# Sliding-window attention in the mixer: score, softmax and transpose path for the two key blocks, with the surrounding engine order rearranged

A Trainium2 kernel in raw Bass, reviewed for correctness before it was run.

## The reference

~~~python
import math
import jax, jax.numpy as jnp
from jax import lax
import numpy as np
D_MODEL = 1024
BATCH = 1
SEQ = 1024
DEPTH = 1
HEAD_DIM = 64
CONV_WIDTH = D_MODEL // 2
CONV_K = 3
N_Q_HEADS = (D_MODEL // 2) // HEAD_DIM
N_KV_HEADS = 2
Q_PER_KV = N_Q_HEADS // N_KV_HEADS
ATTN_WIDTH = N_Q_HEADS * HEAD_DIM
KV_WIDTH = N_KV_HEADS * HEAD_DIM
MIX_WIDTH = CONV_WIDTH + ATTN_WIDTH
IN_WIDTH = 3 * CONV_WIDTH + ATTN_WIDTH + 2 * KV_WIDTH
WINDOW = 128
BLOCK = 128
N_BUCKETS = 32
MAX_DISTANCE = 128
N_EXPERTS = 32
TOP_K = 4
D_FF = D_MODEL
SWIGLU_LIMIT = 7.0
SWIGLU_ALPHA = 1.702
MOE_BLOCK = 128
EPS = 1e-5
kernel_name = "hymba_conv_swa_sink_t5_moe_block"
def rms_norm(x, g):
    xf = x.astype(jnp.float32)
    y = xf * lax.rsqrt(jnp.mean(xf * xf, axis=-1, keepdims=True) + EPS)
    return (y * g.astype(jnp.float32)).astype(x.dtype)
def t5_bucket(rel):
    n = jnp.maximum(rel, 0)
    max_exact = N_BUCKETS // 2
    nf = jnp.maximum(n, 1).astype(jnp.float32)
    large = max_exact + (jnp.log(nf / max_exact) / math.log(MAX_DISTANCE / max_exact)
                         * (N_BUCKETS - max_exact)).astype(jnp.int32)
    large = jnp.minimum(large, N_BUCKETS - 1)
    return jnp.where(n < max_exact, n, large)
def causal_short_conv(u, conv_w):
    S = u.shape[1]
    up = jnp.pad(u, ((0, 0), (CONV_K - 1, 0), (0, 0)))
    y = conv_w[CONV_K - 1] * up[:, CONV_K - 1:CONV_K - 1 + S]
    for j in range(CONV_K - 1):
        y = y + conv_w[j] * up[:, j:j + S]
    return y
def sliding_window_attention(q, k, v, sinks, rel_bias):
    B, S = q.shape[0], q.shape[1]
    nb = S // BLOCK
    qb = q.reshape(B, nb, BLOCK, N_KV_HEADS, Q_PER_KV, HEAD_DIM)
    def with_prev(t):
        tb = t.reshape(B, nb, BLOCK, N_KV_HEADS, HEAD_DIM)
        prev = jnp.pad(tb[:, :-1], ((0, 0), (1, 0), (0, 0), (0, 0), (0, 0)))
        return jnp.concatenate([prev, tb], axis=2)
    kw, vw = with_prev(k), with_prev(v)
    scores = jnp.einsum('bnqkgd,bnskd->bnkgqs', qb, kw,
                        preferred_element_type=jnp.float32) * (HEAD_DIM ** -0.5)
    qi = jnp.arange(BLOCK, dtype=jnp.int32)
    kj = jnp.arange(2 * BLOCK, dtype=jnp.int32)
    rel = qi[:, None] + BLOCK - kj[None, :]
    bias = rel_bias.astype(jnp.float32)[t5_bucket(rel)]
    bias = jnp.transpose(bias, (2, 0, 1)).reshape(N_KV_HEADS, Q_PER_KV, BLOCK, 2 * BLOCK)
    in_window = (rel >= 0) & (rel < WINDOW)
    key_pos = jnp.arange(nb, dtype=jnp.int32)[:, None] * BLOCK - BLOCK + kj[None, :]
    mask = in_window[None] & (key_pos >= 0)[:, None, :]
    logits = jnp.where(mask[None, :, None, None], scores + bias[None, None], -jnp.inf)
    sink = sinks.astype(jnp.float32).reshape(1, 1, N_KV_HEADS, Q_PER_KV, 1, 1)
    m = jnp.maximum(jnp.max(logits, axis=-1, keepdims=True), sink)
    p = jnp.exp(logits - m)
    denom = jnp.sum(p, axis=-1, keepdims=True) + jnp.exp(sink - m)
    out = jnp.einsum('bnkgqs,bnskd->bnqkgd', (p / denom).astype(v.dtype), vw)
    return out.reshape(B, S, ATTN_WIDTH)
def clamped_swiglu(hid):
    x_glu, x_lin = hid[..., ::2], hid[..., 1::2]
    x_glu = jnp.minimum(x_glu, SWIGLU_LIMIT)
    x_lin = jnp.clip(x_lin, -SWIGLU_LIMIT, SWIGLU_LIMIT)
    return x_glu * jax.nn.sigmoid(SWIGLU_ALPHA * x_glu) * (x_lin + 1.0)
def moe_ffn(h, w_router, b_router, w1, b1, w2, b2):
    T = h.shape[0]
    logits = jnp.matmul(h, w_router, preferred_element_type=jnp.float32) + b_router.astype(jnp.float32)
    top_vals, top_idx = lax.top_k(logits, TOP_K)
    gates = jax.nn.softmax(top_vals, axis=-1)
    e_flat = top_idx.reshape(-1).astype(jnp.int32)
    tok_flat = jnp.repeat(jnp.arange(T, dtype=jnp.int32), TOP_K)
    g_flat = gates.reshape(-1)
    order = jnp.argsort(e_flat, stable=True)
    e_s, tok_s, g_s = e_flat[order], tok_flat[order], g_flat[order]
    counts = jnp.bincount(e_flat, length=N_EXPERTS).astype(jnp.int32)
    starts = jnp.cumsum(counts) - counts
    padded = (counts + MOE_BLOCK - 1) // MOE_BLOCK * MOE_BLOCK
    pad_ends = jnp.cumsum(padded)
    pad_starts = pad_ends - padded
    dest = pad_starts[e_s] + (jnp.arange(T * TOP_K, dtype=jnp.int32) - starts[e_s])
    n_blocks = -(-(T * TOP_K + N_EXPERTS * MOE_BLOCK) // MOE_BLOCK)
    n_slots = n_blocks * MOE_BLOCK
    slot_tok = jnp.zeros((n_slots,), jnp.int32).at[dest].set(tok_s)
    slot_gate = jnp.zeros((n_slots,), jnp.float32).at[dest].set(g_s)
    block_start = jnp.arange(n_blocks, dtype=jnp.int32) * MOE_BLOCK
    block_expert = jnp.minimum(jnp.searchsorted(pad_ends, block_start, side='right'),
                               N_EXPERTS - 1).astype(jnp.int32)
    def expert_block(args):
        toks, gts, e = args
        xb = h[toks]
        hid = xb @ w1[e] + b1[e]
        yb = clamped_swiglu(hid) @ w2[e] + b2[e]
        return yb * gts[:, None].astype(yb.dtype)
    y_slots = lax.map(expert_block, (slot_tok.reshape(n_blocks, MOE_BLOCK),
                                     slot_gate.reshape(n_blocks, MOE_BLOCK), block_expert))
    y_slots = y_slots.reshape(n_slots, h.shape[-1])
    return jnp.zeros_like(h).at[slot_tok].add(y_slots.astype(h.dtype))
def setup_inputs(seed: int = 0) -> dict:
    key = jax.random.key(seed)
    ks = jax.random.split(key, 20)
    f32 = jnp.float32
    nrm = lambda k, shape, s: jax.random.normal(k, shape, f32) * s
    return {
        "x": nrm(ks[0], (BATCH, SEQ, D_MODEL), 1.0),
        "norm_mix": 1.0 + nrm(ks[1], (DEPTH, D_MODEL), 0.02),
        "w_in": nrm(ks[2], (DEPTH, D_MODEL, IN_WIDTH), D_MODEL ** -0.5),
        "b_in": nrm(ks[3], (DEPTH, IN_WIDTH), 0.02),
        "conv_w": nrm(ks[4], (DEPTH, CONV_K, CONV_WIDTH), CONV_K ** -0.5),
        "q_norm": 1.0 + nrm(ks[5], (DEPTH, HEAD_DIM), 0.02),
        "k_norm": 1.0 + nrm(ks[6], (DEPTH, HEAD_DIM), 0.02),
        "sinks": nrm(ks[7], (DEPTH, N_Q_HEADS), 1.0),
        "rel_bias": nrm(ks[8], (N_BUCKETS, N_Q_HEADS), 0.1),
        "out_norm_conv": 1.0 + nrm(ks[9], (DEPTH, CONV_WIDTH), 0.02),
        "out_norm_attn": 1.0 + nrm(ks[10], (DEPTH, ATTN_WIDTH), 0.02),
        "w_out": nrm(ks[11], (DEPTH, MIX_WIDTH, D_MODEL), MIX_WIDTH ** -0.5),
        "b_out": nrm(ks[12], (DEPTH, D_MODEL), 0.02),
        "norm_ffn": 1.0 + nrm(ks[13], (DEPTH, D_MODEL), 0.02),
        "w_router": nrm(ks[14], (DEPTH, D_MODEL, N_EXPERTS), D_MODEL ** -0.5),
        "b_router": nrm(ks[15], (DEPTH, N_EXPERTS), 0.01),
        "w1": nrm(ks[16], (DEPTH, N_EXPERTS, D_MODEL, 2 * D_FF), D_MODEL ** -0.5),
        "b1": nrm(ks[17], (DEPTH, N_EXPERTS, 2 * D_FF), 0.02),
        "w2": nrm(ks[18], (DEPTH, N_EXPERTS, D_FF, D_MODEL), D_FF ** -0.5),
        "b2": nrm(ks[19], (DEPTH, N_EXPERTS, D_MODEL), 0.02),
    }
def reference(x, norm_mix, w_in, b_in, conv_w, q_norm, k_norm, sinks, rel_bias,
              out_norm_conv, out_norm_attn, w_out, b_out, norm_ffn,
              w_router, b_router, w1, b1, w2, b2):
    B, S, D = x.shape
    cuts = [CONV_WIDTH, 2 * CONV_WIDTH, 3 * CONV_WIDTH, 3 * CONV_WIDTH + ATTN_WIDTH,
            3 * CONV_WIDTH + ATTN_WIDTH + KV_WIDTH]
    for l in range(DEPTH):
        h = rms_norm(x, norm_mix[l])
        proj = h @ w_in[l] + b_in[l]
        b_gate, c_gate, u, q, k, v = jnp.split(proj, cuts, axis=-1)
        y_conv = b_gate * causal_short_conv(c_gate * u, conv_w[l])
        q = rms_norm(q.reshape(B, S, N_Q_HEADS, HEAD_DIM), q_norm[l])
        k = rms_norm(k.reshape(B, S, N_KV_HEADS, HEAD_DIM), k_norm[l])
        v = v.reshape(B, S, N_KV_HEADS, HEAD_DIM)
        y_attn = sliding_window_attention(q, k, v, sinks[l], rel_bias)
        mix = jnp.concatenate([rms_norm(y_conv, out_norm_conv[l]),
                               rms_norm(y_attn, out_norm_attn[l])], axis=-1)
        x = x + mix @ w_out[l] + b_out[l]
        h2 = rms_norm(x, norm_ffn[l]).reshape(B * S, D)
        x = x + moe_ffn(h2, w_router[l], b_router[l], w1[l], b1[l], w2[l], b2[l]).reshape(B, S, D)
    return x
_drawn_inputs = setup_inputs
def setup_inputs(seed=0):
    import zlib
    import numpy as np
    out = dict(_drawn_inputs(seed))
    spreads = {}
    factors = {'sinks': 5.325, 'b1': 6.852, 'b2': 7.921}
    for name, (base, spread) in spreads.items():
        noise = np.random.default_rng([zlib.crc32(name.encode()), seed]).standard_normal(out[name].shape)
        drawn = base * np.exp(spread * noise) if base else spread * noise
        out[name] = __import__('jax').numpy.asarray(drawn.astype(out[name].dtype))
    for name, factor in factors.items():
        out[name] = (out[name] * factor).astype(out[name].dtype)
    return out
~~~

## The kernel before

This version passed the check below.

Parts that the change does not touch are left out, as marked.

~~~python
from contextlib import ExitStack
import numpy as np
import concourse.bass as bass
from concourse import mybir
ALU = mybir.AluOpType
ACT = mybir.ActivationFunctionType
F32 = mybir.dt.float32
BF16 = mybir.dt.bfloat16
I32 = mybir.dt.int32
U32 = mybir.dt.uint32
AX_X = mybir.AxisListType.X
P = 128
D = 1024
S = 1024
NB = S // P
KD = D // P
CW = 512
CC = CW // P
HD = 64
NH = 8
HALF = NH // 2
NKV = 2
AW = NH * HD
KVW = NKV * HD
QKV0 = 3 * CW
IN_W = 3 * CW + AW + 2 * KVW
NBUCKET = 32
MAX_DISTANCE = 128
NE = 32
TOP_K = 4
LIMIT = 7.0
ALPHA = 1.702
EPS = 1e-5
MASKED = -1e30
CAP = 256
SIZE_STEP = 8
SIZES = tuple(range(P, 209, SIZE_STEP)) + (CAP,)
TILE = 32
TILES = 3
SLIM = TILES * TILE
PIECES = 12
P1 = 8
LOADS = PIECES // 2
PW = 256
LW = 2 * PW
W1_LOADS = P1 // 2
Q = 32
RING = 6
REL_W = 384
C_ID, C_TRI, C_IOTA, C_ONES, C_E, C_PART, C_TOK, C_HOT = 0, 128, 256, 512, 640, 672, 673, 721
C_STACK = 689
C_MASK = C_HOT + REL_W
C_FLIP = C_MASK + REL_W
C_W = C_FLIP + P
# ... lines 55 to 101 left out
def mixer(nc, x_rows, out_rows, h2_rows, rel_rows, norm_mix, w_in, b_in, conv_w, q_norm, k_norm, sinks,
# ... lines 103 to 105 left out
    with ExitStack() as ctx:
        def sb(name, shape, dt=F32):
            return ctx.enter_context(nc.sbuf_tensor(name, shape, dt))
        def ps(name, shape):
            return ctx.enter_context(nc.psum_tensor(name, shape, F32))
        all_sems = []
        def sem(name):
            all_sems.append(ctx.enter_context(nc.semaphore(name)))
# ... lines 114 to 155 left out
        conv_t = sb("conv_t", [P, 3, P])
        conv_y = sb("conv_y", [P, CC, P])
        conv_sq = sb("conv_sq", [P, CC, P])
        conv_s = sb("conv_s", [P, CC, P])
        probs = sb("probs", [P, NH, 2 * P])
        pT = sb("pT", [P, 2, 2, HALF * P])
        attn_ss = sb("attn_ss", [P, P])
        attnT = sb("attnT", [P, CC, P])
        x1 = sb("x1", [P, D])
        h2 = sb("h2", [P, D])
        h2T = sb("h2T", [P, KD, P])
        small = sb("small", [P, 160])
        bias_prev = h2[:].rearrange("p (h q) -> p h q", h=NH)
# ... lines 169 to 191 left out
        ps_kv = ps("ps_kv", [P, 512])
        ps_c = ps("ps_c", [P, 2, 512])
        ps_s = ps("ps_s", [P, 2048])
        ps_heads = ps_s[:].rearrange("p (h k) -> p h k", h=NH)
        ps_route = ps_s[:, 1024:1024 + NE]
        ps_parts = ps_s[:, 1536:1536 + P]
        ps_turned = [[ps_q[:], ps_kv[:]], [ps_s[:, 1024:1536], ps_s[:, 1536:2048]]]
        early_loaded = sem("early_loaded")
        late_loaded = sem("late_loaded")
        qkv_b_loaded = sem("qkv_b_loaded")
        qkv_w_loaded = [sem(f"qkv_w_loaded{i}") for i in range(2)]
        conv_w_loaded = [sem(f"conv_w_loaded{i}") for i in range(CC // 2)]
        out_w_loaded = sem("out_w_loaded")
# ... lines 205 to 243 left out
        biased = [event(f"biased_{i}") for i in ("first", "second")]
        bias_switched = sem("bias_switched")
        neg_ready = [event(f"neg_ready_{i}") for i in ("first", "second")]
        exped = [event(f"exped_{i}") for i in ("first", "second")]
        denom_ready = event("denom_ready_second")
        probs_ready = [event(f"probs_ready_{i}") for i in ("first", "second")]
        p_turned = [[event(f"p_turned_{i}{j}") for j in range(2)] for i in ("first", "second")]
        pT_ready = [[event(f"pT_ready_{i}{j}") for j in range(2)] for i in ("first", "second")]
        av_done = event("av_done")
        attn_squared = event("attn_squared")
        attn_joined = event("attn_joined")
        attn_summed = event("attn_summed")
        attnT_ready = event("attnT_ready")
# ... lines 257 to 310 left out
        def _(sp):
# ... lines 312 to 315 left out
            for i in range(2):
                part = slice(i * KD // 2, (i + 1) * KD // 2)
                sp.dma_start(w_in_sb[:, part, QKV0:IN_W], w_rows[:, part, QKV0:IN_W]).then_inc(qkv_w_loaded[i], 16)
            sp.dma_start(b_qkv_row[:], b_in[0, QKV0:IN_W].partition_broadcast(P)).then_inc(qkv_b_loaded, 16)
            wait(sp, x_normed, 0)
            sp.dma_start(x_in[:], x_rows[P:2 * P, :]).then_inc(x_loaded.sem, 16)
            sp.wait_ge(rel_made, 1)
            sp.dma_start(rel_rows, rel_row).then_inc(rel_stored, 16)
            def load_conv_w(pair):
                for j in range(3):
                    part = slice(j * CW + 2 * pair * P, j * CW + 2 * (pair + 1) * P)
                    sp.dma_start(w_in_sb[:, :, part], w_rows[:, :, part]).then_inc(conv_w_loaded[pair], 16)
            sp.wait_ge(rel_stored, 16)
            slanted = bass.AP(tensor=rel_rows.tensor, offset=0, ap=[[1, P], [REL_W, NH], [1, 2 * P]])
            sp.dma_start(probs[:], slanted).then_inc(bias_loaded, 16)
            for pair in range(CC // 2):
                load_conv_w(pair)
            sp.dma_start(w_out_sb[:, 0:CC, :], w_out[0, 0:CW, :].rearrange("(k p) n -> p k n", p=P)).then_inc(out_w_loaded, 16)
            for i in range(2):
                first = CW + i * AW // 2
# ... lines 336 to 339 left out
            def load_block(n, rows):
                wait(sp, x_normed, n)
                sp.dma_start(x_in[:], rows).then_inc(x_loaded.sem, 16)
            def load_residual(t):
# ... lines 344 to 351 left out
        def _(pool):
# ... lines 353 to 368 left out
            def add_taps_pool(t, c):
# ... lines 370 to 377 left out
                nc.gpsimd.tensor_tensor(conv_t[:, 2, :], conv_t[:, 1, :], conv_t[:, 0, :], ALU.add).then_inc(tapped[c].sem, 1)
            def one_block(t, more, first=False):
                pstep.n = 0
                if more:
# ... lines 382 to 384 left out
                if first:
                    wait(pool, biased[1], t)
                    nc.gpsimd.tensor_tensor(bias_all[:, :, 0:P], bias_prev[:],
                                            cst[:, C_ONES:C_ONES + P].unsqueeze(1).broadcast_to([P, NH, P]),
                                            ALU.mult).then_inc(bias_switched, 1)
                for i in range(CC - 1):
                    wait(pool, conv_out[i], t)
                wait(pool, conv_mixed, t - 1)
                nc.gpsimd.tensor_tensor(conv_s[:, 0:3, :], conv_y[:, 0:3, :], conv_g_col[:, 0:3].unsqueeze(2).broadcast_to([P, 3, P]),
                                        ALU.mult).then_inc(conv_scaled.sem, 1)
                add_taps_pool(t, 3)
                wait(pool, conv_out[3], t)
                nc.gpsimd.tensor_tensor(conv_s[:, 3:4, :], conv_y[:, 3:4, :], conv_g_col[:, 3:4].unsqueeze(2).broadcast_to([P, 1, P]),
                                        ALU.mult).then_inc(conv_scaled_last.sem, 1)
                pool.wait_ge(late_loaded, all_late)
                wait(pool, res_loaded, t)
# ... lines 401 to 410 left out
        def _(act):
# ... lines 412 to 414 left out
            def norm_x(n):
                wait(act, x_rstd, n)
                nc.scalar.activation(xn[:], x_in[:], ACT.Copy, scale=rstd_x).then_inc(x_normed.sem, 1)
            def scale_hT(n):
                wait(act, hT_raw, n - 1)
# ... lines 420 to 426 left out
            def add_u_bias(t, c):
# ... lines 428 to 432 left out
                nc.scalar.activation(conv_u[:, c % 2, :], ps_c[:, c % 2, 2 * P:3 * P], ACT.Identity,
                                     bias=b_in_col[:, 2 * CC + c:2 * CC + c + 1]).then_inc(u_ready[c].sem, 1)
            def exp_half(t, i):
                wait(act, neg_ready[i], t)
                for h in range(HALF):
                    s = HALF * i + h
                    nc.scalar.activation(probs[:, s, :], probs[:, s, :], ACT.Exp, bias=neg_top[:, s:s + 1],
                                         accum_out=row_sum[:, s:s + 1])
                part = slice(i * HALF, (i + 1) * HALF)
                nc.scalar.activation(sink_exp[:, part], sink_gap[:, part], ACT.Exp).then_inc(exped[i].sem, 1)
            def turn_read_act(t, i):
                wait(act, p_turned[i][1], t)
                nc.scalar.copy(pT[:, i, 1, :], ps_turned[i][1]).then_inc(pT_ready[i][1].sem, 1)
            square_x(0)
            norm_x(0)
            act.wait_ge(vectors_ready, 1)
            nc.scalar.activation(q_scale_col[:], q_norm_col, ACT.Copy, scale=HD ** -0.5).then_inc(scale_made, 1)
            square_qk(0)
            act.wait_ge(scale_made, 1)
            act.wait_ge(cleared, 6)
            def one_block(t, more):
# ... lines 454 to 456 left out
                wait(act, qk_turned, t)
                nc.scalar.copy(kT[:, :, 0, :], kT[:, :, 1, :]).then_inc(k_shifted.sem, 1)
                wait(act, k_shifted, t)
                nc.scalar.activation(kT[:, :, 1, :], ps_s[:, 512:512 + 2 * P].rearrange("p (v k) -> p v k", v=2),
                                     ACT.Copy, scale=k_norm_col)
                nc.scalar.activation(qT[:].rearrange("p h q -> p (h q)"), ps_s[:, 0:512],
                                     ACT.Copy, scale=q_scale_col[:]).then_inc(qT_ready.sem, 1)
                add_u_bias(t, 1)
                if more:
                    norm_x(t + 1)
                exp_half(t, 0)
                add_u_bias(t, 2)
                exp_half(t, 1)
                wait(act, denom_ready, t)
                for s in range(HALF, NH):
                    last = nc.scalar.activation(probs[:, s, :], probs[:, s, :], ACT.Copy, scale=rdenom[:, s:s + 1])
                last.then_inc(probs_ready[1].sem, 1)
                add_u_bias(t, 3)
                turn_read_act(t, 0)
                turn_read_act(t, 1)
                wait(act, conv_out[3], t)
                nc.scalar.activation(conv_sq[:], conv_y[:], ACT.Square).then_inc(conv_squared.sem, 1)
                wait(act, attnT_ready, t)
                nc.scalar.activation(qk_sq[:, 0:AW], ps_c[:, 0, :],
                                     ACT.Square).then_inc(attn_squared.sem, 1)
                if more:
# ... lines 483 to 492 left out
                wait(act, parts_routed, t)
                nc.scalar.copy(route_parts[:], ps_parts).then_inc(parts_read.sem, 1)
                if more:
                    square_qk(t + 1)
# ... lines 497 to 504 left out
        def _(dve):
            def mean(ss, ms, width):
                return nc.vector.tensor_scalar(ms, ss, 1.0 / width, EPS, ALU.mult, ALU.add)
            def x_to_mean(n):
                wait(dve, x_squared, n)
                mean(ss_x, ms_x, D).then_inc(x_mean.sem, 1)
            def turn_xn(n, first, count):
                for s in range(first, first + count):
                    a, c = s // 4, s % 4
# ... lines 514 to 569 left out
                vstep.did(ins)
                dve.wait_ge(vstep.sem, vstep.value(t))
            def add_bias(t, i):
                part = slice(i * HALF, (i + 1) * HALF)
                nc.vector.tensor_tensor(probs[:, part, :], ps_heads[:, part, :], bias_all[:, part, :],
                                        ALU.add).then_inc(biased[i].sem, 1)
            def find_top(t, i):
                part = slice(i * HALF, (i + 1) * HALF)
                then_wait(t, nc.vector.tensor_tensor(top[:, part], denom[:, part], sink_slots[:, part], ALU.max))
                nc.vector.tensor_tensor(sink_gap[:, part], sink_slots[:, part], top[:, part], ALU.subtract)
                nc.vector.tensor_scalar(neg_top[:, part], top[:, part], -1.0, None,
                                        ALU.mult).then_inc(neg_ready[i].sem, 1)
            def normalise(t, i):
                part = slice(i * HALF, (i + 1) * HALF)
                wait(dve, exped[i], t)
                then_wait(t, nc.vector.tensor_tensor(denom[:, part], row_sum[:, part], sink_exp[:, part], ALU.add))
                if i == 1:
                    nc.vector.reciprocal(rdenom[:, part], denom[:, part]).then_inc(denom_ready.sem, 1)
                    return
                then_wait(t, nc.vector.reciprocal(rdenom[:, part], denom[:, part]))
                nc.vector.tensor_tensor(probs[:, part, :], probs[:, part, :],
                                        rdenom[:, part].unsqueeze(2).broadcast_to([P, HALF, 2 * P]),
                                        ALU.mult).then_inc(probs_ready[i].sem, 1)
            def turn_h2(t):
                wait(dve, h2_ready, t)
                wait(dve, parts_routed, t - 1)
                for a in range(P // 32):
                    rows = h2[a * 32:(a + 1) * 32, :].rearrange("p (k c j) -> p k c j", c=P // 32, j=32)
                    for c in range(P // 32):
                        last = nc.vector.transpose(h2T[c * 32:(c + 1) * 32, :, a * 32:(a + 1) * 32], rows[:, :, c, :])
                last.then_inc(h2_squared_off.sem, 1)
            def read_turned(t, i, j):
                wait(dve, p_turned[i][j], t)
                nc.vector.tensor_copy(pT[:, i, j, :], ps_turned[i][j]).then_inc(pT_ready[i][j].sem, 1)
            dve.wait_ge(cleared, 6)
            x_to_mean(0)
            dve.wait_ge(early_loaded, all_early)
            nc.vector.tensor_copy(sink_slots[:].rearrange("p (g b a) -> p g b a", g=2, b=2),
                                  sink_row[:].rearrange("p (g a b) -> p g b a", g=2, b=2)).then_inc(slots_made, 1)
            nc.vector.tensor_copy(rel_bias_slots[:].rearrange("p (g b a) -> p g b a", g=2, b=2),
# ... lines 610 to 613 left out
            dve.wait_ge(vectors_turned, 1)
            nc.vector.tensor_copy(vectors[:], ps_s[:, 512:554]).then_inc(vectors_ready, 1)
            dve.wait_ge(vectors_ready, 1)
            dve.wait_ge(slots_made, 2)
# ... lines 618 to 620 left out
            norm_qk(0)
            dve.wait_ge(bias_turned, 1)
            nc.vector.tensor_copy(bias_prev[:], ps_heads[:, :, 0:P]).then_inc(bias_flipped, 1)
            nc.vector.tensor_copy(bias_all[:, :, P:2 * P], ps_heads[:, :, P:2 * P]).then_inc(bias_flipped, 1)
            dve.wait_ge(bias_flipped, 2)
            nc.vector.tensor_copy(tri_b[:], cst[:, C_TRI:C_TRI + P])
            nc.vector.tensor_copy(ones_b[:], cst[:, C_ONES:C_ONES + P])
            nc.vector.scalar_tensor_tensor(out=token[:], in0=cst[:, C_TOK:C_TOK + NB], scalar=32.0,
                                           in1=cst[:, C_TOK + NB:C_TOK + 2 * NB], op0=ALU.mult, op1=ALU.add)
            nc.vector.tensor_scalar(limits[:, 0, :], cst[:, C_IOTA:C_IOTA + len(SIZES) - 1], float(SIZE_STEP), float(SIZES[0]),
                                    ALU.mult, ALU.add)
            nc.vector.tensor_scalar(marks[:, 0:len(SIZES)], cst[:, C_IOTA:C_IOTA + len(SIZES)], float(P),
                                    float(P * (2 - len(SIZES)) - P // 2), ALU.mult, ALU.add)
            nc.vector.tensor_copy(marks[:, len(SIZES):], cst[:, C_IOTA:C_IOTA + 1])
            def one_block(t, more, first=False):
# ... lines 636 to 641 left out
                gate_output(t, 0)
                gate_input(t, 1)
                wait(dve, scored[0], t)
                if not first:
                    dve.wait_ge(bias_switched, 1)
                add_bias(t, 0)
                wait(dve, biased[0], t)
                then_wait(t, nc.vector.tensor_reduce(denom[:, 0:HALF], probs[:, 0:HALF, :], AX_X, ALU.max))
                wait(dve, scored[1], t)
                add_bias(t, 1)
                find_top(t, 0)
                add_taps(t, 1)
                gate_output(t, 1)
                wait(dve, biased[1], t)
                then_wait(t, nc.vector.tensor_reduce(denom[:, HALF:NH], probs[:, HALF:NH, :], AX_X, ALU.max))
                find_top(t, 1)
                normalise(t, 0)
                gate_input(t, 2)
                normalise(t, 1)
                gate_output(t, 2)
                gate_input(t, 3)
                read_turned(t, 0, 0)
                read_turned(t, 1, 0)
                gate_output(t, 3)
                if more:
                    wait(dve, x_normed, t + 1)
                    turn_xn(t + 1, 0, 4)
                wait(dve, conv_squared, t)
                nc.vector.tensor_reduce(conv_ss[:], conv_sq[:].rearrange("p c q -> p q c"), AX_X,
                                        ALU.add).then_inc(conv_joined.sem, 1)
                wait(dve, av_done, t)
                nc.vector.tensor_tensor(attnT[:].rearrange("p (a b) q -> p a b q", b=2),
                                        ps_c[:, 0, :].rearrange("p (a b q) -> p a b q", b=2, q=P),
                                        attn_g_col.rearrange("p (b a) -> p a b", a=2).unsqueeze(3).broadcast_to([P, 2, 2, P]),
                                        ALU.mult).then_inc(attnT_ready.sem, 1)
                wait(dve, attn_squared, t)
                nc.vector.tensor_reduce(attn_ss[:], attn_sq.rearrange("p c q -> p q c"), AX_X,
                                        ALU.add).then_inc(attn_joined.sem, 1)
                if more:
                    turn_xn(t + 1, 4, 6)
                wait(dve, attn_summed, t)
                wait(dve, conv_summed, t)
                then_wait(t, nc.vector.tensor_copy(ss_ca, ps_kv[:, 2 * P:2 * P + 2]))
                mean(ss_ca, ms_ca, CW).then_inc(ca_mean.sem, 1)
                wait(dve, conv_mixed, t)
                wait(dve, ca_rstd, t)
                wait(dve, res_biased, t)
                wait(dve, stored, t - 1)
                if first:
                    dve.wait_ge(bias_switched, 1)
                dve.wait_ge(late_loaded, all_late)
                then_wait(t, nc.vector.scalar_tensor_tensor(out=x1[:], in0=ps_s[:, 0:D], scalar=rstd_ca[:, 0:1],
                                                            in1=x_res[:], op0=ALU.mult, op1=ALU.add))
                if more:
                    turn_xn(t + 1, 10, 6)
                wait(dve, attn_mixed, t)
                nc.vector.scalar_tensor_tensor(out=x1[:], in0=ps_s[:, D:2 * D], scalar=rstd_ca[:, 1:2],
                                               in1=x1[:], op0=ALU.mult, op1=ALU.add).then_inc(x1_ready.sem, 1)
                wait(dve, x1_squared, t)
                mean(ss_f, ms_f, D).then_inc(f_mean.sem, 1)
                wait(dve, f_rstd, t)
# ... lines 703 to 711 left out
                nc.vector.tensor_copy(best_f[:, 0:1], route_sc[:, 0:1])
                then_wait(t, nc.vector.max(best, route_sc[:]))
                nc.vector.tensor_scalar(neg_best, best[:, 0:1], -1.0, None, ALU.mult).then_inc(best_ready.sem, 1)
                then_wait(t, nc.vector.max_index(best_i[:], best, route_sc[:]))
# ... lines 716 to 726 left out
                then_wait(t, nc.vector.tensor_scalar(gate4, exp4, rsum4, None, ALU.mult))
                then_wait(t, nc.vector.tensor_tensor(hot_g[:], hot[:], gate4.unsqueeze(2).broadcast_to([P, TOP_K, NE]),
                                                     ALU.mult))
                nc.vector.tensor_reduce(gates[:, bass.ds(t, 1), :].rearrange("p o e -> p (o e)"),
# ... lines 731 to 737 left out
        def _(pe):
# ... lines 739 to 742 left out
            def project_q(n):
                for k in range(KD):
# ... lines 745 to 747 left out
                    pe.matmul(ps_q[:], hT[:, k, :], w_in_sb[:, k, QKV0:QKV0 + AW], start=(k == 0), stop=(k == KD - 1))
            def project_kv(n, ks=range(KD)):
                for k in ks:
                    last = pe.matmul(ps_kv[:, 0:2 * KVW], hT[:, k, :], w_in_sb[:, k, QKV0 + AW:IN_W],
                                     start=(k == 0), stop=(k == KD - 1))
                if ks[-1] == KD - 1:
                    last.then_inc(qkv_done.sem, 1)
            def route_quarters(t, more):
                if more:
                    wait(pe, h2_squared_off, t)
# ... lines 758 to 770 left out
                        last = pe.matmul(ps_c[:, c % 2, j * P:(j + 1) * P], w_in_sb[:, k, first:first + P],
                                         hT[:, k, :], start=(k == 0), stop=(k == KD - 1))
                if parts[-1] == 2:
                    last.then_inc(conv_done[c].sem, 1)
            def turn_p(t, i):
                wait(pe, probs_ready[i], t)
                for j in range(2):
                    for h in range(HALF):
                        s = HALF * i + h
                        last = pe.transpose(ps_turned[i][j][:, h * P:(h + 1) * P], probs[:, s, j * P:(j + 1) * P], ident)
                    last.then_inc(p_turned[i][j].sem, 1)
            def attend(t):
                wait(pe, v_ready, t)
                wait(pe, conv_out[2], t)
                for j in range(2):
                    for i in range(2):
                        wait(pe, pT_ready[i][j], t)
                    for i in range(2):
                        last = pe.matmul(ps_c[i * HD:(i + 1) * HD, 0, :], v_keys[:, j, i * HD:(i + 1) * HD], pT[:, i, j, :],
                                         start=(j == 0), stop=(j == 1), tile_position=(0, i * HD))
                last.then_inc(av_done.sem, 1)
            def sum_squares(t, joined, ss, i, done):
                wait(pe, joined, t)
                pe.matmul(ps_kv[:, 2 * P + i:2 * P + i + 1], ss[:], cst[:, C_ONES:C_ONES + 1],
                          start=True, stop=True).then_inc(done.sem, 1)
# ... lines 796 to 803 left out
            pe.matmul(ps_s[0:NH, 0:REL_W], rel_bias_slots[:], rel_const[0:NBUCKET, 0:REL_W],
                      start=True, stop=True).then_inc(rel_summed, 1)
            pe.transpose(ps_s[:, 512:554], vector_rows, ident[0:42, 0:42]).then_inc(vectors_turned, 1)
            wait(pe, x_normed, 0)
            turn_x(0, 0)
            turn_x(0, 1)
# ... lines 810 to 818 left out
            def one_block(t, more):
# ... lines 820 to 832 left out
                for s in (0, 2, 1, 3, 4, 6, 5, 7):
# ... lines 834 to 838 left out
                    if s % HALF == HALF - 1:
                        last.then_inc(scored[s // HALF].sem, 1)
                wait(pe, conv_out[0], t)
                project_conv(t, 2)
                wait(pe, conv_out[1], t)
                project_conv(t, 3)
                for i in range(2):
                    turn_p(t, i)
                attend(t)
                wait(pe, conv_scaled, t)
                wait(pe, biased[1], t)
                pe.wait_ge(out_w_loaded, 48)
                for n in range(2):
                    for k in range(CC):
                        if n == 0 and k == CC - 1:
                            wait(pe, conv_scaled_last, t)
                        last = pe.matmul(ps_s[:, n * 512:(n + 1) * 512], conv_s[:, k, :],
                                         w_out_sb[:, k, n * 512:(n + 1) * 512], start=(k == 0), stop=(k == CC - 1))
                    if n == 0:
                        sum_squares(t, conv_joined, conv_ss, 0, conv_summed)
                last.then_inc(conv_mixed.sem, 1)
                sum_squares(t, attn_joined, attn_ss, 1, attn_summed)
                wait(pe, attnT_ready, t)
                for n in range(2):
                    for k in range(CC):
                        last = pe.matmul(ps_s[:, D + n * 512:D + (n + 1) * 512], attnT[:, k, :],
                                         w_out_sb[:, CC + head_of(k), n * 512:(n + 1) * 512], start=(k == 0), stop=(k == CC - 1))
# ... lines 866 to 890 left out
def experts(nc, h2_rows, out_rows, w1, b1, w2, b2, cst, tri_b, ones_b, picked, gates, before, token, limits, marks):
# ... lines 892 to 895 left out
    BITS, DIGITS = 6, 4
    WORDS = len(SIZES) // DIGITS
    COLUMNS = len(SIZES) + 1
# ... lines 899 to 901 left out
    with ExitStack() as ctx:
        def sb(name, shape, dt=F32):
            return ctx.enter_context(nc.sbuf_tensor(name, shape, dt))
        def ps(name, shape):
            return ctx.enter_context(nc.psum_tensor(name, shape, F32))
        def sem(name):
            return ctx.enter_context(nc.semaphore(name))
# ... lines 909 to 1051 left out
        TABLES = 6
# ... lines 1053 to 1214 left out
        def _(act):
            nc.scalar.copy(gate_parts[:, :, 0, :], gates[:]).then_inc(parts_cast[0], 1)
            nc.scalar.copy(iota_b[:], cst[:, C_IOTA:C_IOTA + CAP]).then_inc(counters_copied, 1)
            act.wait_ge(parts_left[0], 1)
            nc.scalar.copy(gate_parts[:, :, 1, :], other[:]).then_inc(parts_cast[1], 1)
            nc.scalar.copy(entry[:, :, 0], cst[:, C_TOK:C_TOK + NB]).then_inc(counters_copied, 1)
            nc.scalar.copy(entry[:, :, 1], cst[:, C_TOK + NB:C_TOK + 2 * NB]).then_inc(counters_copied, 1)
            for bank in ps_flat:
                nc.scalar.activation(bank, cst[:, 0:2 * CAP], ACT.Copy, scale=0.0).then_inc(units_cleared, 1)
            act.wait_ge(parts_left[1], 1)
            nc.scalar.copy(gate_parts[:, :, 2, :], gates[:]).then_inc(parts_cast[2], 1)
            act.wait_ge(biases_turned, 1)
            turned = ps_flat[0].rearrange("p (j u e) -> p j u e", u=2, e=NE)
            b1_units = b1T[:].rearrange("p (j u) e -> p j u e", u=2)
            nc.scalar.copy(b1_units[:, :, 0, :], turned[:, :, 0, :]).then_inc(biases_read, 1)
            nc.scalar.activation(b1_units[:, :, 1, :], turned[:, :, 1, :], ACT.Identity,
                                 bias=cst[:, C_ONES:C_ONES + 1]).then_inc(biases_read, 1)
            nc.scalar.copy(b2T[:], ps_flat[1][:, 0:KD * NE].rearrange(
                "p (m e) -> p m e", e=NE)).then_inc(biases_read, 1)
            act.wait_ge(biases_read, 3)
            for i in (0, 2):
                wait(act, x_turned[i], 0)
                nc.scalar.copy(xT[:, 2 * i:2 * i + 2, :], ps_x[i][:]).then_inc(xT_read, 1)
            def wide_job(q):
                e = expert_of(act, q)
                wait(act, unit_read[PIECES - 1], q - 1)
                nc.scalar.copy(b2_cur[:], b2T[:, :, bass.ds(e, 1)].rearrange("p m o -> p (m o)")).then_inc(b2_ready.sem, 1)
                for p in range(P1):
                    wait(act, glu_ready[p], q)
                    nc.scalar.activation(sig[:, p % 3, :], glu[:, p % 3, :], ACT.Sigmoid,
                                         scale=ALPHA).then_inc(sig_ready[p].sem, 1)
                wait(act, b2_ready, q)
                for p in range(P1, PIECES):
# ... lines 1248 to 1257 left out
            def narrow_job(t, q):
                for c in range(W1_LOADS):
                    wait(act, min_ready[c], t)
                    nc.scalar.activation(sig[:, c % 2, :], glu[:, c % 2, :], ACT.Sigmoid,
                                         scale=ALPHA).then_inc(sigmoid_ready[c].sem, 1)
                wait(act, last_turned, t)
                nc.scalar.copy(act_T[:, KD - 2:KD, 0:P], ps_act[:, 0:2, :]).then_inc(actT_ready[W1_LOADS - 1].sem, 1)
                wait(act, b2_loaded, t)
                wait(act, cur_ready, q)
                nc.scalar.activation(b2_row[:], b2_row[:], ACT.Copy, scale=gate_cur[:, 0:1]).then_inc(b2_gated.sem, 1)
            wide, slim_jobs, narrow_jobs, full = job_counts(act)
            with act.If(wide > 0):
                with act.Fori(0, wide) as q:
                    wide_job(q)
            def slim_sigmoid(s, t):
                wait_round(act, slim_min, s, t)
                nc.scalar.activation(sig[:, t, :], glu[:, t, :], ACT.Sigmoid, scale=ALPHA).then_inc(slim_sig.sem, 1)
            def slim_read_act(s, t):
                wait_round(act, slim_turned, s, t)
# ... lines 1277 to 1287 left out
            with act.If(slim_jobs > 0):
                with act.Fori(0, slim_jobs) as s:
# ... lines 1290 to 1297 left out
                    nc.scalar.activation(b2_row[0:SLIM, :], b2_row[0:SLIM, :], ACT.Copy,
                                         scale=gate_cur[0:SLIM, 0:1]).then_inc(slim_b2.sem, 1)
                    slim_read_act(s, 2)
                    slim_read_out(s, q, 0)
# ... lines 1302 to 1307 left out
        def _(dve):
# ... lines 1309 to 1320 left out
            def read_list(t):
# ... lines 1322 to 1325 left out
                v.scalar_tensor_tensor(out=idx_next[:], in0=list_sb[:, :, 0], scalar=32.0, in1=list_sb[:, :, 1],
                                       op0=ALU.mult, op1=ALU.add).then_inc(idx_ready.sem, 1)
                v.tensor_reduce(gate_next[:], list_sb[:, :, 2:5], AX_X, ALU.add).then_inc(gate_summed.sem, 1)
            dve.wait_ge(parts_cast[0], 1)
            v.tensor_tensor(other[:], gates[:], gate_parts[:, :, 0, :], ALU.subtract).then_inc(parts_left[0], 1)
# ... lines 1331 to 1366 left out
            dve.wait_ge(parts_left[1], 1)
            then_wait(v.tensor_tensor(other[:], counts[:].unsqueeze(1).broadcast_to([P, NB, NE]), rank[:], ALU.subtract))
            then_wait(v.tensor_tensor(other[:], other[:], token[:].unsqueeze(2).broadcast_to([P, NB, NE]), ALU.add))
            dve.wait_ge(keys_spread, 1)
            then_wait(v.scalar_tensor_tensor(out=earlier[:], in0=ps_list[:, 2 * P:3 * P], scalar=order_key[:], in1=one_row,
# ... lines 1372 to 1400 left out
            def finish(q, p):
# ... lines 1402 to 1404 left out
                v.scalar_tensor_tensor(out=act_T[:, p, :], in0=lin[:, p % 3, :], scalar=1.0 - LIMIT, in1=sig[:, p % 3, :],
                                       op0=ALU.max, op1=ALU.mult).then_inc(act_ready[p].sem, 1)
            def turn_x(t, squares):
                for a in range(squares):
# ... lines 1409 to 1455 left out
            def read_narrow_list(t):
# ... lines 1457 to 1459 left out
                v.scalar_tensor_tensor(out=idx_next[:, 0:1], in0=list_sb[:, 0, 0:1], scalar=32.0, in1=list_sb[:, 0, 1:2],
                                       op0=ALU.mult, op1=ALU.add).then_inc(idx_ready.sem, 1)
                v.tensor_reduce(gate_next[:, 0:1], list_sb[:, 0, 2:5], AX_X, ALU.add).then_inc(gate_summed.sem, 1)
            def clip_rows(t, q, c):
                if c == 0:
# ... lines 1465 to 1471 left out
                v.tensor_scalar(lin[:, c % 2, :], pairs[:, :, 1], LIMIT, -LIMIT, ALU.min,
                                ALU.max).then_inc(hid_biased[c].sem, 1)
            def finish_rows(t, c):
                wait(dve, hid_biased[c], t)
# ... lines 1476 to 1519 left out
            def slim_clip_round(s, q, t):
# ... lines 1521 to 1534 left out
                v.tensor_scalar(glu[:, t, :], pairs[:, :, 0], LIMIT, None, ALU.min).then_inc(slim_min.sem, 1)
                v.tensor_scalar(lin[:, t, :], pairs[:, :, 1], LIMIT, -LIMIT, ALU.min, ALU.max).then_inc(slim_clip.sem, 1)
            def slim_finish_round(s, t):
                wait_round(dve, slim_clip, s, t)
# ... lines 1539 to 1570 left out
        def _(pe):
# ... lines 1572 to 1584 left out
            def piece(q, p, n):
# ... lines 1586 to 1591 left out
                for u in range(2):
                    for k in range(KD):
                        if p == P1 and u == 0 and k in (0, 6, 7):
                            wait(pe, act_ready[max(k, 5)], q)
                        if p < P1:
                            w, moving = w_slot[:, p // 2, k, first + u:first + PW:2], xT
# ... lines 1598 to 1808 left out
def program(nc, x, norm_mix, w_in, b_in, conv_w, q_norm, k_norm, sinks, rel_bias, out_norm_conv,
# ... lines 1810 to 1812 left out
    h2_rows = nc.dram_tensor("h2_rows", (S, D), F32, kind="Internal").ap()
    rel_rows = nc.dram_tensor("rel_rows", (NH, REL_W), F32, kind="Internal").ap()
    with ExitStack() as ctx:
        cst = ctx.enter_context(nc.sbuf_tensor("cst", [P, C_HOT], F32))
        tri_b = ctx.enter_context(nc.sbuf_tensor("tri_b", [P, P], BF16))
        ones_b = ctx.enter_context(nc.sbuf_tensor("ones_b", [P, P], BF16))
        picked = ctx.enter_context(nc.sbuf_tensor("picked", [P, NB, NE], BF16))
        gates = ctx.enter_context(nc.sbuf_tensor("gates", [P, NB, NE], F32))
        before = ctx.enter_context(nc.sbuf_tensor("before", [P, NB + 1, NE], BF16))
        token = ctx.enter_context(nc.sbuf_tensor("token", [P, NB], F32))
        limits = ctx.enter_context(nc.sbuf_tensor("limits", [P, 2, len(SIZES) - 1], F32))
        marks = ctx.enter_context(nc.sbuf_tensor("marks", [P, len(SIZES) + 1], F32))
# ... lines 1825 to 1828 left out
_INS = ["x", "norm_mix", "w_in", "b_in", "conv_w", "q_norm", "k_norm", "sinks", "rel_bias", "out_norm_conv",
        "out_norm_attn", "w_out", "b_out", "norm_ffn", "w_router", "b_router", "w1", "b1", "w2", "b2"]
def kernel(**inputs):
# ... lines 1832 to 1837 left out
    for name in _INS:
        a = _np.ascontiguousarray(inputs[name])
        arrays[f"in_{name}_dram"] = a
        args.append(nc.dram_tensor(f"in_{name}_dram", a.shape, _mybir.dt.from_np(a.dtype), kind="ExternalInput").ap())
    const = constants()
    arrays["const_dram"] = const
    args.append(nc.dram_tensor("const_dram", const.shape, F32, kind="ExternalInput").ap())
    args.append(nc.dram_tensor("out_dram", (1, S, D), F32, kind="ExternalOutput").ap())
# ... lines 1846 to 1849 left out
~~~

## The change

The window equals the block length, so for each query and each key column exactly one of the previous-block and current-block keys is visible. The change takes the maximum of the two masked logits. Exponent, normalisation and transpose then run over 128 columns instead of 256. After the transpose, 0/1 masks in `keys_in` split the probabilities into previous and current halves for the value matmul. Half of the convolution's output projection moves ahead of `attend`, and the transposes of the next block's input are spread differently over VectorE's waits.

~~~diff
--- before.py
+++ after.py
@@ -158,8 +158,9 @@
         conv_sq = sb("conv_sq", [P, CC, P])
         conv_s = sb("conv_s", [P, CC, P])
         probs = sb("probs", [P, NH, 2 * P])
         pT = sb("pT", [P, 2, 2, HALF * P])
+        keys_in = sb("keys_in", [P, 2, P])
         attn_ss = sb("attn_ss", [P, P])
         attnT = sb("attnT", [P, CC, P])
         x1 = sb("x1", [P, D])
         h2 = sb("h2", [P, D])
@@ -194,9 +195,9 @@
         ps_s = ps("ps_s", [P, 2048])
         ps_heads = ps_s[:].rearrange("p (h k) -> p h k", h=NH)
         ps_route = ps_s[:, 1024:1024 + NE]
         ps_parts = ps_s[:, 1536:1536 + P]
-        ps_turned = [[ps_q[:], ps_kv[:]], [ps_s[:, 1024:1536], ps_s[:, 1536:2048]]]
+        ps_turned = [ps_q[:], ps_s[:, 1024:1536]]
         early_loaded = sem("early_loaded")
         late_loaded = sem("late_loaded")
         qkv_b_loaded = sem("qkv_b_loaded")
         qkv_w_loaded = [sem(f"qkv_w_loaded{i}") for i in range(2)]
@@ -246,9 +247,11 @@
         neg_ready = [event(f"neg_ready_{i}") for i in ("first", "second")]
         exped = [event(f"exped_{i}") for i in ("first", "second")]
         denom_ready = event("denom_ready_second")
         probs_ready = [event(f"probs_ready_{i}") for i in ("first", "second")]
-        p_turned = [[event(f"p_turned_{i}{j}") for j in range(2)] for i in ("first", "second")]
+        p_turned = [event(f"p_turned_{i}") for i in ("first", "second")]
+        joined = [event(f"keys_joined_{i}") for i in ("first", "second")]
+        keys_made = sem("keys_made")
         pT_ready = [[event(f"pT_ready_{i}{j}") for j in range(2)] for i in ("first", "second")]
         av_done = event("av_done")
         attn_squared = event("attn_squared")
         attn_joined = event("attn_joined")
@@ -435,15 +438,12 @@
             def exp_half(t, i):
                 wait(act, neg_ready[i], t)
                 for h in range(HALF):
                     s = HALF * i + h
-                    nc.scalar.activation(probs[:, s, :], probs[:, s, :], ACT.Exp, bias=neg_top[:, s:s + 1],
+                    nc.scalar.activation(probs[:, s, 0:P], probs[:, s, 0:P], ACT.Exp, bias=neg_top[:, s:s + 1],
                                          accum_out=row_sum[:, s:s + 1])
                 part = slice(i * HALF, (i + 1) * HALF)
                 nc.scalar.activation(sink_exp[:, part], sink_gap[:, part], ACT.Exp).then_inc(exped[i].sem, 1)
-            def turn_read_act(t, i):
-                wait(act, p_turned[i][1], t)
-                nc.scalar.copy(pT[:, i, 1, :], ps_turned[i][1]).then_inc(pT_ready[i][1].sem, 1)
             square_x(0)
             norm_x(0)
             act.wait_ge(vectors_ready, 1)
             nc.scalar.activation(q_scale_col[:], q_norm_col, ACT.Copy, scale=HD ** -0.5).then_inc(scale_made, 1)
@@ -468,13 +468,11 @@
                 add_u_bias(t, 2)
                 exp_half(t, 1)
                 wait(act, denom_ready, t)
                 for s in range(HALF, NH):
-                    last = nc.scalar.activation(probs[:, s, :], probs[:, s, :], ACT.Copy, scale=rdenom[:, s:s + 1])
+                    last = nc.scalar.activation(probs[:, s, 0:P], probs[:, s, 0:P], ACT.Copy, scale=rdenom[:, s:s + 1])
                 last.then_inc(probs_ready[1].sem, 1)
                 add_u_bias(t, 3)
-                turn_read_act(t, 0)
-                turn_read_act(t, 1)
                 wait(act, conv_out[3], t)
                 nc.scalar.activation(conv_sq[:], conv_y[:], ACT.Square).then_inc(conv_squared.sem, 1)
                 wait(act, attnT_ready, t)
                 nc.scalar.activation(qk_sq[:, 0:AW], ps_c[:, 0, :],
@@ -572,8 +570,15 @@
             def add_bias(t, i):
                 part = slice(i * HALF, (i + 1) * HALF)
                 nc.vector.tensor_tensor(probs[:, part, :], ps_heads[:, part, :], bias_all[:, part, :],
                                         ALU.add).then_inc(biased[i].sem, 1)
+            def join_keys(t, i):
+                part = slice(i * HALF, (i + 1) * HALF)
+                wait(dve, biased[i], t)
+                nc.vector.tensor_tensor(probs[:, part, 0:P], probs[:, part, 0:P], probs[:, part, P:2 * P],
+                                        ALU.max).then_inc(joined[i].sem, 1)
+                wait(dve, joined[i], t)
+                then_wait(t, nc.vector.tensor_reduce(denom[:, part], probs[:, part, 0:P], AX_X, ALU.max))
             def find_top(t, i):
                 part = slice(i * HALF, (i + 1) * HALF)
                 then_wait(t, nc.vector.tensor_tensor(top[:, part], denom[:, part], sink_slots[:, part], ALU.max))
                 nc.vector.tensor_tensor(sink_gap[:, part], sink_slots[:, part], top[:, part], ALU.subtract)
@@ -586,10 +591,10 @@
                 if i == 1:
                     nc.vector.reciprocal(rdenom[:, part], denom[:, part]).then_inc(denom_ready.sem, 1)
                     return
                 then_wait(t, nc.vector.reciprocal(rdenom[:, part], denom[:, part]))
-                nc.vector.tensor_tensor(probs[:, part, :], probs[:, part, :],
-                                        rdenom[:, part].unsqueeze(2).broadcast_to([P, HALF, 2 * P]),
+                nc.vector.tensor_tensor(probs[:, part, 0:P], probs[:, part, 0:P],
+                                        rdenom[:, part].unsqueeze(2).broadcast_to([P, HALF, P]),
                                         ALU.mult).then_inc(probs_ready[i].sem, 1)
             def turn_h2(t):
                 wait(dve, h2_ready, t)
                 wait(dve, parts_routed, t - 1)
@@ -597,11 +602,15 @@
                     rows = h2[a * 32:(a + 1) * 32, :].rearrange("p (k c j) -> p k c j", c=P // 32, j=32)
                     for c in range(P // 32):
                         last = nc.vector.transpose(h2T[c * 32:(c + 1) * 32, :, a * 32:(a + 1) * 32], rows[:, :, c, :])
                 last.then_inc(h2_squared_off.sem, 1)
-            def read_turned(t, i, j):
-                wait(dve, p_turned[i][j], t)
-                nc.vector.tensor_copy(pT[:, i, j, :], ps_turned[i][j]).then_inc(pT_ready[i][j].sem, 1)
+            def read_turned(t, i):
+                wait(dve, p_turned[i], t)
+                for j in range(2):
+                    nc.vector.tensor_tensor(pT[:, i, j, :].rearrange("p (h q) -> p h q", h=HALF),
+                                            ps_turned[i].rearrange("p (h q) -> p h q", h=HALF),
+                                            keys_in[:, j, :].unsqueeze(1).broadcast_to([P, HALF, P]),
+                                            ALU.mult).then_inc(pT_ready[i][j].sem, 1)
             dve.wait_ge(cleared, 6)
             x_to_mean(0)
             dve.wait_ge(early_loaded, all_early)
             nc.vector.tensor_copy(sink_slots[:].rearrange("p (g b a) -> p g b a", g=2, b=2),
@@ -623,8 +632,12 @@
             nc.vector.tensor_copy(bias_prev[:], ps_heads[:, :, 0:P]).then_inc(bias_flipped, 1)
             nc.vector.tensor_copy(bias_all[:, :, P:2 * P], ps_heads[:, :, P:2 * P]).then_inc(bias_flipped, 1)
             dve.wait_ge(bias_flipped, 2)
             nc.vector.tensor_copy(tri_b[:], cst[:, C_TRI:C_TRI + P])
+            nc.vector.tensor_tensor(keys_in[:, 1, :], cst[:, C_TRI:C_TRI + P], ident, ALU.add).then_inc(keys_made, 1)
+            dve.wait_ge(keys_made, 1)
+            nc.vector.tensor_scalar(keys_in[:, 0, :], keys_in[:, 1, :], -1.0, 1.0, ALU.mult, ALU.add).then_inc(keys_made, 1)
+            dve.wait_ge(keys_made, 2)
             nc.vector.tensor_copy(ones_b[:], cst[:, C_ONES:C_ONES + P])
             nc.vector.scalar_tensor_tensor(out=token[:], in0=cst[:, C_TOK:C_TOK + NB], scalar=32.0,
                                            in1=cst[:, C_TOK + NB:C_TOK + 2 * NB], op0=ALU.mult, op1=ALU.add)
             nc.vector.tensor_scalar(limits[:, 0, :], cst[:, C_IOTA:C_IOTA + len(SIZES) - 1], float(SIZE_STEP), float(SIZES[0]),
@@ -644,29 +657,29 @@
                 wait(dve, scored[0], t)
                 if not first:
                     dve.wait_ge(bias_switched, 1)
                 add_bias(t, 0)
-                wait(dve, biased[0], t)
-                then_wait(t, nc.vector.tensor_reduce(denom[:, 0:HALF], probs[:, 0:HALF, :], AX_X, ALU.max))
+                join_keys(t, 0)
                 wait(dve, scored[1], t)
                 add_bias(t, 1)
                 find_top(t, 0)
                 add_taps(t, 1)
                 gate_output(t, 1)
-                wait(dve, biased[1], t)
-                then_wait(t, nc.vector.tensor_reduce(denom[:, HALF:NH], probs[:, HALF:NH, :], AX_X, ALU.max))
+                join_keys(t, 1)
                 find_top(t, 1)
                 normalise(t, 0)
                 gate_input(t, 2)
                 normalise(t, 1)
                 gate_output(t, 2)
                 gate_input(t, 3)
-                read_turned(t, 0, 0)
-                read_turned(t, 1, 0)
+                if more:
+                    wait(dve, x_normed, t + 1)
+                    turn_xn(t + 1, 0, 2)
+                read_turned(t, 0)
+                read_turned(t, 1)
                 gate_output(t, 3)
                 if more:
-                    wait(dve, x_normed, t + 1)
-                    turn_xn(t + 1, 0, 4)
+                    turn_xn(t + 1, 2, 4)
                 wait(dve, conv_squared, t)
                 nc.vector.tensor_reduce(conv_ss[:], conv_sq[:].rearrange("p c q -> p q c"), AX_X,
                                         ALU.add).then_inc(conv_joined.sem, 1)
                 wait(dve, av_done, t)
@@ -677,13 +690,15 @@
                 wait(dve, attn_squared, t)
                 nc.vector.tensor_reduce(attn_ss[:], attn_sq.rearrange("p c q -> p q c"), AX_X,
                                         ALU.add).then_inc(attn_joined.sem, 1)
                 if more:
-                    turn_xn(t + 1, 4, 6)
+                    turn_xn(t + 1, 6, 6)
                 wait(dve, attn_summed, t)
                 wait(dve, conv_summed, t)
                 then_wait(t, nc.vector.tensor_copy(ss_ca, ps_kv[:, 2 * P:2 * P + 2]))
                 mean(ss_ca, ms_ca, CW).then_inc(ca_mean.sem, 1)
+                if more:
+                    turn_xn(t + 1, 12, 4)
                 wait(dve, conv_mixed, t)
                 wait(dve, ca_rstd, t)
                 wait(dve, res_biased, t)
                 wait(dve, stored, t - 1)
@@ -691,10 +706,8 @@
                     dve.wait_ge(bias_switched, 1)
                 dve.wait_ge(late_loaded, all_late)
                 then_wait(t, nc.vector.scalar_tensor_tensor(out=x1[:], in0=ps_s[:, 0:D], scalar=rstd_ca[:, 0:1],
                                                             in1=x_res[:], op0=ALU.mult, op1=ALU.add))
-                if more:
-                    turn_xn(t + 1, 10, 6)
                 wait(dve, attn_mixed, t)
                 nc.vector.scalar_tensor_tensor(out=x1[:], in0=ps_s[:, D:2 * D], scalar=rstd_ca[:, 1:2],
                                                in1=x1[:], op0=ALU.mult, op1=ALU.add).then_inc(x1_ready.sem, 1)
                 wait(dve, x1_squared, t)
@@ -773,13 +786,17 @@
                 if parts[-1] == 2:
                     last.then_inc(conv_done[c].sem, 1)
             def turn_p(t, i):
                 wait(pe, probs_ready[i], t)
-                for j in range(2):
-                    for h in range(HALF):
-                        s = HALF * i + h
-                        last = pe.transpose(ps_turned[i][j][:, h * P:(h + 1) * P], probs[:, s, j * P:(j + 1) * P], ident)
-                    last.then_inc(p_turned[i][j].sem, 1)
+                for h in range(HALF):
+                    last = pe.transpose(ps_turned[i][:, h * P:(h + 1) * P], probs[:, HALF * i + h, 0:P], ident)
+                last.then_inc(p_turned[i].sem, 1)
+            def mix_conv(ks):
+                for n in range(2):
+                    for k in ks:
+                        last = pe.matmul(ps_s[:, n * 512:(n + 1) * 512], conv_s[:, k, :],
+                                         w_out_sb[:, k, n * 512:(n + 1) * 512], start=(k == 0), stop=(k == CC - 1))
+                return last
             def attend(t):
                 wait(pe, v_ready, t)
                 wait(pe, conv_out[2], t)
                 for j in range(2):
@@ -843,21 +860,16 @@
                 wait(pe, conv_out[1], t)
                 project_conv(t, 3)
                 for i in range(2):
                     turn_p(t, i)
-                attend(t)
                 wait(pe, conv_scaled, t)
                 wait(pe, biased[1], t)
                 pe.wait_ge(out_w_loaded, 48)
-                for n in range(2):
-                    for k in range(CC):
-                        if n == 0 and k == CC - 1:
-                            wait(pe, conv_scaled_last, t)
-                        last = pe.matmul(ps_s[:, n * 512:(n + 1) * 512], conv_s[:, k, :],
-                                         w_out_sb[:, k, n * 512:(n + 1) * 512], start=(k == 0), stop=(k == CC - 1))
-                    if n == 0:
-                        sum_squares(t, conv_joined, conv_ss, 0, conv_summed)
-                last.then_inc(conv_mixed.sem, 1)
+                mix_conv((0, 1))
+                attend(t)
+                wait(pe, conv_scaled_last, t)
+                mix_conv((2, 3)).then_inc(conv_mixed.sem, 1)
+                sum_squares(t, conv_joined, conv_ss, 0, conv_summed)
                 sum_squares(t, attn_joined, attn_ss, 1, attn_summed)
                 wait(pe, attnT_ready, t)
                 for n in range(2):
                     for k in range(CC):
~~~

## The check

The check is the build for the chip, then a run in the instruction-level simulator with its race detector on. The run must end, and the outputs must be finite and agree with the reference within bounds. The ways it can end:

A. it passes
B. a data race: two accesses to the same memory (SBUF, PSUM or DRAM) that nothing orders, a PSUM bank conflict among them
C. a semaphore race: a wait that different increments can meet, or an increment or clear that is not ordered with a wait and can change what the wait sees
D. deadlock or hang: instructions wait on each other for ever, whether the build finds the cycle, the simulator stops, or the run times out
E. NaN or inf turns up in an output or on the way
F. wrong values: finite, but they differ from the reference by more than the check allows
G. a read of memory that was never written or still holds another tile's data, or an access out of bounds
H. the build refuses the kernel: no space, an operand or instruction that the hardware rules do not allow, or a check of the builder such as low-precision accumulation
I. the chip stops the program with an error

## The review, before the run

**Algebra.** Key `kj` is visible when `0 <= qi + 128 - kj < 128`. In the previous block that means k > q, and in the current block k <= q, so the two sets are complementary in every column. `ALU.max` of a real logit and one near -1e30 returns the real one. In block 0 the columns with k > q are masked on both sides, so the maximum stays near -1e30 and `Exp` gives 0. `row_sum` over 128 columns is then the whole sum.

**Masks.** After the transpose, partitions are keys and the free axis is queries. `keys_in[:, 1, :]` must be k <= q. It is `C_TRI` plus the identity, which is right if `C_TRI` is strictly upper, as an exclusive prefix count through `lhsT` would need. `constants()` is not shown, so this is inferred. `keys_in[:, 0, :]` is one minus that. Both writes are ordered by `keys_made` at 1 and 2.

**probs.** `join_keys` waits `biased[i]`, writes columns 0:P, waits `joined[i]` and then reduces. ScalarE reads after `neg_ready[i]`, which comes later on VectorE. `add_bias(t+1)` overwrites both halves only after VectorE has waited `p_turned[0]` and `p_turned[1]`, so the transposes have read them. There were two `then_wait` reductions per block and there still are, so the `vstep` numbering holds.

**PSUM.**
- `ps_turned[0]` is `ps_q`. `ps_turned[1]` is `ps_s[:, 1024:1536]`, whose scores `add_bias(t, 1)` has read before `probs_ready[1]`.
- Both `pT_ready[i][j]` now come from VectorE. `attend` waits all four, so the later projection into `ps_s[:, D:]` and the next `project_q` follow the reads.
- `mix_conv((0, 1))` opens groups in the two banks of `ps_s[:, 0:1024]` after `biased[1]`. The instructions between it and `mix_conv((2, 3))` write only `ps_c` bank 0. No `start` touches the open banks, so accumulation continues correctly.
- `conv_scaled` covers `conv_s` 0..2. `conv_scaled_last` is waited before k = 3.

**Earlier transposes of the next input.** This place deserves the least trust, because the body of `turn_xn` is not shown.
- The squares are 0–1, 2–5, 6–11 and 12–15, so all 16 appear once and in order.
- The first two now precede `gate_output(t, 3)`. They follow `gate_input(t, 3)`, which needs `conv_u` and hence `u_ready[3]`. ScalarE raises that only after reading the result of `project_conv(t, 3)`, the last reader of `hT` for this block.
- The last four now precede the first `x1` read of `ps_s[:, 0:D]`, so TensorE may start `project_q(t+1)` and `project_kv(t+1)` earlier. Those write `ps_q` and `ps_kv`.
- The `ss_ca` read of `ps_kv` is fenced by `then_wait` before `turn_xn(t + 1, 12, 4)`.
- Next-block writes into `ps_s[:, 0:768]` need normalised q and k. ScalarE runs `square_qk(t + 1)` only after `parts_routed(t)`, which lies well after both `x1` reads.

**Deadlock.** TensorE now needs `conv_scaled` before `attend`. GpSimd gets there from `conv_out[0..2]` and `conv_mixed(t-1)`, and VectorE raises `conv_out[2]` before `read_turned`. `conv_out[3]` needs `p_turned`, which TensorE issues before the new waits. `conv_joined` precedes VectorE's wait on `av_done`. `x_normed(t+1)` precedes `exp_half` on ScalarE, so the earlier wait on it adds no cycle. `out_w_loaded` reaches 48 from SyncE DMAs that depend only on preamble events.

**Semaphores.** `p_turned` drops from four events to two, `joined` adds two and `keys_made` adds one. Each has one incrementing engine.

**Lost orderings.** ScalarE no longer writes `pT`. TensorE still learns that ScalarE has read `ps_c` chunk 3, through VectorE's wait on `u_ready[3]` before `pT_ready`. `pT` is rewritten only after `av_done(t-1)`.

**Space and operands.** `keys_in` costs 1 KiB per partition. `read_turned` has one PSUM input and one broadcast SBUF input, which VectorE allows. `ident` must be visible outside the TensorE function, and its definition is not shown.

**Numerics.** Multiplying by 0 or 1 is exact. Only the order of the softmax sum changes.

Chances: A 83%, B 5%, C 1%, D 3%, E 1%, F 4%, G 1%, H 2%, I 0%.

Forecast: A

## The result

The version passed the check. It also gave the right result on a Trainium2 chip.

## Which parts matter

Each of these was run through the same check:

- the change without its part at lines 627 to 656 (from `nc.vector.tensor_copy(ones_b[:], cst[:, C_ONES:C_ONES + P])`) of the kernel before: read memory that it had not written, or went out of bounds ("RuntimeError: Attempt to read data for sbuf tensor keys_in (id: 49) accessed memory that's uninitialized")
- the change without its part at lines 695 to 859 (from `if more:`) of the kernel before: was refused by the build ("IndexError: too many indices for AP: access pattern is 1-dimensional, but 2 were indexed /   line 752, in mixer: @block.tensor /   line 903, in _: one_block(t, True)")

## Why

**One logit per key column.** `rel = q + 128 - kj` must lie in 0..127. Column k of the previous block is therefore visible only for k > q, and column k of the current block only for k <= q. `join_keys` takes `ALU.max` of the two, so the near -1e30 side drops out and the 128 columns hold every visible logit. In block 0 the columns k > q are masked on both sides. They stay near -1e30, and `Exp` turns them into 0. A window shorter than the block would still work, because columns masked on both sides vanish. A longer one would leave two visible keys in a column, and `max` would lose one (not run).

**Splitting the probabilities again.** `read_turned` multiplies the one transposed block by `keys_in[:, j, :]`. Slot 1 is `C_TRI` plus the identity, and slot 0 is one minus slot 1. The right output is consistent with a strict upper `C_TRI`. An inclusive triangle would put 2 and -1 on the diagonal, and swapped slots would send weights to the wrong block's values (neither run). The run without the part at lines 627 to 656 stopped on an uninitialised `keys_in`. That settles that `read_turned` depends on those two writes. That part also held both calls of `join_keys`, of which the stopped run says nothing. `keys_made` at 1 orders the second behind the first, and at 2 it orders both ahead of the loop on the same engine.

**Accumulation held open across `attend`.** `mix_conv((0, 1))` starts groups in the two banks of `ps_s[:, 0:1024]`, and `mix_conv((2, 3))` ends them. The flags are `start=(k == 0)`, so the second call has no start and adds. Between the calls TensorE writes only `ps_c[:, 0, :]`, a different bank. The Trainium skill's PSUM page says a starting matmul clears the written-bits of its whole bank, over the quadrants it writes. A start at the first k of each call, or an intervening start in either bank, would have lost the first half of the sum where it cleared the bits (not run).

**Reused PSUM.** `ps_turned` is now `ps_q` and `ps_s[:, 1024:1536]`. The second held scores, which `add_bias(t, 1)` reads before `probs_ready[1]` can be raised. VectorE reads both back before it raises `pT_ready`. `attend` waits for all four of those events, ahead of the attention projection into `ps_s[:, D:]`.

**The wait order.** In TensorE's code `turn_p` comes first, then the wait on `conv_scaled`, then `attend`, then `conv_scaled_last`. In VectorE's code `read_turned` comes before `gate_output(t, 3)`, which feeds the last convolution chunk. Of the convolution's chunks, `conv_scaled` needs only 0 to 2, which precede `read_turned`. Had the `conv_scaled_last` wait been placed ahead of `turn_p`, TensorE would have waited for chunk 3, while VectorE waited in `read_turned` for `p_turned` that TensorE had not yet reached (not run).

**Squares of the next input.** The calls are (0, 2), (2, 4), (6, 6) and (12, 4), so all 16 are covered once. The read of `ss_ca` from `ps_kv` is fenced by `then_wait` ahead of the last four. Most of the body of `turn_xn`, and the places in TensorE's code where the next projections start, are not printed. The clean race detector is the evidence there.

**What the evidence leaves open.** The run without the part at lines 695 to 859 was refused because the old transpose code indexes a flat `ps_turned` twice. It shows only that the two shapes belong together. It says nothing of the split accumulation or of the moved transposes, and neither was tested alone.

## On a chip

The Trainium skill's PSUM page says that two engines in one bank and quadrant at once collide and can read wrong data. Whether two unordered accesses overlap depends on real timing, which a simulated schedule need not match. This version also gave the right result on a Trainium2 chip, which agrees with the orderings read from the code, though one right result does not exclude every overlap.

## The review in hindsight

The forecast was right. The deciding steps were "the two sets are complementary in every column", which closes the risk that the maximum drops a visible logit, and "No `start` touches the open banks, so accumulation continues correctly", which closes the risk of the split projection. The check of deadlock also named the pair that matters: `conv_out[3]` sits behind `p_turned`, and TensorE raises `p_turned` before its new waits.

One real flaw is the unmarked inference in "which needs `conv_u` and hence `u_ready[3]`". The body of `gate_input` is left out, so that chain was plausible rather than read, although the review did mark `turn_xn` and `constants()` as not shown. The pass supports the conclusion without confirming each link.

## What to carry to other kernels

When two masked halves are folded into one, prove from the index inequality that at most one of them is visible at each position, and check that the masks that unfold them are written before the first read. When an accumulation is split around other matmuls, check that only the first matmul of the first piece in each bank and quadrant carries the start flag and that nothing in between starts in the same bank over the same quadrants. When waits move within an in-order engine, list for each what the other engine must finish first, and where that stands in its own code.
